# Second small GpSimd-issued transfer after the divided output store, with the scratch tile `turn` enlarged and the transfer moved into a helper

A Trainium2 kernel in Tile, reviewed for correctness before it was run.

## The reference

~~~python
import numpy as np
def setup_inputs():
    batch, seq, dim, out_dim = 16, 1024, 512, 768
    return {
        "x": np.random.randn(batch, seq, dim).astype(np.float32),
        "gamma": np.ones(dim, dtype=np.float32),
        "weight": np.random.randn(dim, out_dim).astype(np.float32) * 0.1,
        "eps": np.float32(1e-5),
    }
def reference(x: np.ndarray, gamma: np.ndarray, weight: np.ndarray,
              eps: float) -> np.ndarray:
    rms = np.sqrt(np.mean(x ** 2, axis=-1, keepdims=True) + eps)
    x_norm = x / rms * gamma
    return np.matmul(x_norm, weight).astype(np.float32)
import numpy as _np_drawn
_drawn = setup_inputs
def setup_inputs():
    _np_drawn.random.seed(186132697)
    return _drawn()
~~~

## The kernel before

This version passed the check below.

~~~python
from contextlib import ExitStack
import concourse.bass as bass
import concourse.tile as tile
from concourse import bass_utils, mybir
from concourse._compat import with_exitstack
from concourse import _compat as _cc
_cc.warn_once_per_call_stack = lambda *a, **k: None
if hasattr(_cc, "log"):
    _cc.log.warn_once_per_call_stack = lambda *a, **k: None
F32 = mybir.dt.float32
BF16 = mybir.dt.bfloat16
AF = mybir.ActivationFunctionType
P = 128
WIDE = 512
class Order:
    def __init__(self, tc):
        self.tc, self.ops = tc, []
    def add(self, proc, engine, issue, reads=(), writes=()):
        self.ops.append((proc, engine, issue, list(reads), list(writes)))
    def transfer(self, engine, issue, reads=(), writes=()):
        self.add(None, engine, issue, reads, writes)
    def emit(self):
        nc = self.tc.nc
        streams = {id(e): n for n, e in enumerate((nc.tensor, nc.vector, nc.scalar, nc.gpsimd, nc.sync))}
        writer, readers = {}, {}
        known = [dict() for _ in streams]
        clocks, needs, place, slot_of, slots = [], [], [], {}, []
        count = [0] * len(streams)
        for n, (proc, engine, _, reads, writes) in enumerate(self.ops):
            at = streams[id(engine)]
            if proc is None:
                me, turn = ("transfer", n), 1
            else:
                count[at] += 1
                me, turn = at, count[at]
            written = {writer[cell] for cell in reads + writes if cell in writer}
            read = {d for cell in writes for d in readers.get(cell, ())}
            need = []
            for d in sorted(written | read, reverse=True):
                who, when = place[d]
                if who == me and (engine is nc.tensor or d not in written):
                    continue
                if known[at].get(who, 0) < when:
                    need.append(d)
                    for k, v in clocks[d].items():
                        known[at][k] = max(known[at].get(k, 0), v)
            if proc is None:
                free = [k for k, d in enumerate(slots) if known[at].get(("transfer", d), 0) and engine is not nc.gpsimd]
                if free:
                    slots[free[0]] = n
                else:
                    slots.append(n)
                slot_of[n] = ("slot", slots.index(n))
            clock = dict(known[at])
            clock[me] = turn
            place.append((me, turn))
            clocks.append(clock)
            needs.append(need)
            for cell in reads:
                readers.setdefault(cell, []).append(n)
            for cell in writes:
                writer[cell], readers[cell] = n, []
        awaited = {d for need in needs for d in need}
        seen = {who for clock in known for who in clock}
        last = [n for n, (me, _) in enumerate(place) if me not in seen and not isinstance(me, int)]
        sems, marks, done = {}, {}, {}
        for n in range(len(self.ops)):
            me = slot_of.get(n, place[n][0])
            if n in slot_of or n in awaited:
                if me not in sems:
                    sems[me] = self.tc.alloc_semaphore(f"done{len(sems)}")
                done[me] = done.get(me, 0) + (16 if n in slot_of else 1)
                marks[n] = (sems[me], done[me])
        for n, (proc, engine, issue, _, _) in enumerate(self.ops[:-1]):
            for d in needs[n]:
                engine.wait_ge(*marks[d])
            ins = issue()
            if n in marks:
                ins.then_inc(marks[n][0], 16 if n in slot_of else 1)
        return [marks[n] for n in last if n < len(self.ops) - 1], self.ops[-1][2]
@with_exitstack
def kernel_body(
    ctx: ExitStack,
    tc: tile.TileContext,
    x: bass.AP,
    gamma: bass.AP,
    weight: bass.AP,
    eps: float,
    out: bass.AP,
):
    nc = tc.nc
    PE, DVE, ACT, POOL, SP = nc.tensor, nc.vector, nc.scalar, nc.gpsimd, nc.sync
    order = Order(tc)
    def run(engine, issue, reads=(), writes=()):
        order.add(1, engine, issue, reads, writes)
    x = x.flatten_outer_dims()
    out = out.flatten_outer_dims()
    N, D = x.shape
    _, O = out.shape
    K = D // P
    NT = N // P
    NP = NT // 2
    XG, OG = 16, 8
    FIRST, START, LEAD = 2 * XG, 4, 14
    XTS, OTS = 3, 4
    def stretches(group, parts):
        first, size, i = {}, {}, 0
        for g in range(NT // group):
            for n in parts.get(g, [group]):
                for t in range(i, i + n):
                    first[t], size[t] = i, n
                i += n
        return first, size
    last = NT // OG - 1
    x_first, x_size = stretches(OG, {0: [4, 4]})
    o_first, o_size = stretches(OG, {0: [1, 1, 2, 4], last - 1: [4, 4], last: [4, 2, 2]})
    def rows(ap, i, n):
        base, t = (i - i % OG, OG) if OG <= i < XG else (x_first[i], x_size[i]) if i < OG else (i - i % XG, XG) if i < 2 * XG else (i - i % (2 * XG), 2 * XG)
        return ap[base * P:(base + t) * P, :].rearrange("(p t) d -> p t d", t=t)[:, i - base:i - base + n, :]
    def sb(name, shape, dtype):
        return nc.alloc_sbuf_tensor(name, shape, dtype).ap()
    w_bf = sb("w_bf", [P, K, O], BF16)
    turn = sb("turn", [8, 1], F32)
    eps_sb = sb("eps_sb", [P, 1], F32)
    ident_f = sb("ident_f", [P, P], F32)
    g_sb = sb("g_sb", [P, 2, 2], F32)
    xt = [sb(f"xt{n}", [P, XG, D], F32) for n in range(2)]
    xb = [sb(f"xb{n}", [P, 8, D], BF16) for n in range(2)]
    jk = [sb(f"jk{n}", [P, D], BF16) for n in range(2)]
    xT = [sb(f"xT{n}", [P, 2, 2, P, 2], BF16) for n in range(XTS)]
    xq = [sb(f"xq{n}", [P, 4, D], BF16) for n in range(2)]
    xTq = [sb(f"xTq{n}", [P, 4, 2, P, 2], BF16) for n in range(2)]
    ot = [sb(f"ot{n}", [P, OG, O], F32) for n in range(OTS)]
    ssq = sb("ssq", [P, NT], F32)
    rstd = sb("rstd", [P, NT], F32)
    w_f32 = ot[-1][:, :K, :]
    warm = ot[-1][:, K, :].bitcast(BF16)[:, :WIDE]
    g_row = ot[-1][:2, K + 1, :2 * P].rearrange("h (w c) -> h w c", c=2)
    opening = [("w_f", k) for k in range(K)] + ["warm", "g_row"]
    psum = nc.alloc_psum_tensor("ps", [P, 8 * WIDE], F32).ap()
    ops = [psum[:, 2 * WIDE * n:2 * WIDE * (n + 1)] for n in range(3)]
    tp = [psum[:, WIDE * n:WIDE * (n + 1)].rearrange("p (t h m) -> p t h m", t=2, h=2) for n in (6, 7)]
    def cells(name, slot, i, n=1):
        return [(name, slot, t) for t in range(i, i + n)]
    def x_of(i, n=1):
        return xt[i // XG % 2][:, i % XG:i % XG + n, :], cells("x", i // XG % 2, i % XG, n)
    def load(i):
        dst, to = x_of(i, x_size[i])
        queue = SP if i < FIRST else ACT
        order.transfer(queue, lambda: queue.dma_start(out=dst, in_=rows(x, i, x_size[i])), writes=to)
    starts = [i for i in range(NT) if x_first[i] == i]
    def load_until(i):
        while starts and starts[0] < i:
            load(starts.pop(0))
    def cast(i, n=1):
        src, of = x_of(i, n)
        s = i // 8 % 2
        run(POOL, lambda: POOL.tensor_copy(out=xb[s][:, i % 8:i % 8 + n, :], in_=src), of, cells("xb", s, i % 8, n))
    squares = [0]
    def square(i):
        src, of = x_of(i)
        n = squares[0] % 2
        squares[0] += 1
        run(ACT, lambda: ACT.activation(out=jk[n], in_=src[:, 0, :], func=AF.Square, accum_out=ssq[:, i:i + 1]),
            of, [("jk", n), ("ssq", i)])
    def root(i, n):
        s = slice(i, i + n)
        run(ACT, lambda: ACT.activation(out=ssq[:, s], in_=ssq[:, s], func=AF.Sqrt, scale=1.0 / D, bias=eps_sb),
            [("ssq", t) for t in range(i, i + n)] + ["eps"], [("rms", i)])
        run(DVE, lambda: DVE.reciprocal(out=rstd[:, s], in_=ssq[:, s]), [("rms", i)],
            [("rstd", t) for t in range(i, i + n)])
    def norms(i, n):
        for t in range(n):
            square(i + t)
        root(i, n)
    NORM_GROUPS = [(5, 2), (7, 4)] + [(f, 4) for f in range(11, NP - 5, 4)] + [(NP - 5, 5)]
    norm_end = {f + s - 1: (2 * f, 2 * s) for f, s in NORM_GROUPS}
    norm_turns = {3: [5], 4: [6], 5: [7, 8], 6: [9, 10], **{j: [j + 4] for j in range(7, NP - 6)}, NP - 6: [NP - 2, NP - 1]}
    def norms_of_group(j):
        square(2 * j)
        square(2 * j + 1)
        if j in norm_end:
            root(*norm_end[j])
    def bank(j, t):
        return (j + t) % 2 if j < 3 else j % 2
    def transpose_word(j, t, h):
        s, b = j // 4 % 2, bank(j, t)
        words = xb[s].rearrange("p a d -> p (a d)").bitcast(F32)
        lo = (j % 4 * 2 + t) * (D // 2) + h * P
        run(PE, lambda: PE.transpose(out=tp[b][:, t, h, :], in_=words[:, lo:lo + P], identity=ident_f),
            cells("xb", s, j % 4 * 2 + t) + ["ident"], [("tp", b)])
    xT_of = {}
    def evac(j, t=0, n=2):
        b = bank(j, t)
        src = tp[b].rearrange("p t h m -> p t (h m)").bitcast(BF16)
        dst = xT[j % XTS].rearrange("p t h m c -> p t (h m c)")
        run(DVE, lambda: DVE.tensor_copy(out=dst[:, t:t + n, :], in_=src[:, t:t + n, :]),
            [("tp", b)], cells("xT", j % XTS, t, n))
        for a in range(t, t + n):
            xT_of[2 * j + a] = (xT[j % XTS][:, a], [("xT", j % XTS, a)])
    def transpose_tile(i):
        for h in range(2):
            transpose_word(i // 2, i % 2, h)
        evac(i // 2, i % 2, 1)
    B = 32
    quad_moves = []
    def quad_of(j):
        return j // 2 if (2 * j) % XG >= XG - 4 and 2 * j >= XG else None
    def cast_quad(q):
        src, of = x_of(4 * q, 4)
        s = 4 * q // XG % 2
        run(POOL, lambda: POOL.tensor_copy(out=xq[s], in_=src), of, [("xq", s)])
        for t in range(4):
            xT_of[4 * q + t] = (xTq[s][:, t], [("xTq", s, n) for n in range((P // B) ** 2)])
        words = xq[s].rearrange("p t d -> p (t d)").bitcast(F32).rearrange("p (a w) -> p a w", w=P)
        turned = xTq[s].rearrange("p t h m c -> p (t h m c)").bitcast(F32).rearrange("p (a m) -> p a m", m=P)
        for tokens in range(0, P, B):
            for features in range(0, P, B):
                quad_moves.append((turned[features:features + B, :, tokens:tokens + B],
                                   words[tokens:tokens + B, :, features:features + B], s, len(quad_moves)))
    def move(dst, src, s, n):
        run(DVE, lambda: DVE.transpose(out=dst, in_=src), [("xq", s)], [("xTq", s, n)])
    def move_quad(n):
        for _ in range(min(n, len(quad_moves))):
            move(*quad_moves.pop(0))
    def scale(engine, dst, src, r, reads, writes):
        if engine is ACT:
            run(ACT, lambda: ACT.mul(out=dst, in_=src, mul=r), reads, writes)
        else:
            run(DVE, lambda: DVE.tensor_single_scalar(out=dst, in_=src, scalar=r, op=mybir.AluOpType.mult), reads, writes)
    turns = iter(range(NT + 1))
    def accumulator():
        return next(turns) % 3
    DIVIDED = (104,)
    PARTS = [(POOL, slice(4, 16)), (SP, slice(16, P)), (SP, slice(0, 4))]
    def store(i):
        first, n = o_first[i], o_size[i]
        s = first // OG % OTS
        if i == first + n - 1:
            src, dst = ot[s][:, first % OG:first % OG + n, :], rows(out, first, n)
            for queue, part in PARTS if first in DIVIDED else [(SP, slice(0, P))]:
                store_rows(queue, dst[part], src[part], cells("ot", s, first % OG, n))
    def store_rows(queue, dst, src, of):
        order.transfer(queue, lambda: queue.dma_start(out=dst, in_=src), reads=of)
    def hold(lhsT, of):
        run(PE, lambda: PE.ldweights(lhsT), of)
    def product(dst, lhsT, rhs, start, stop, reads, writes):
        run(PE, lambda: PE.add_instruction(mybir.InstMatmult(
            name=nc.get_next_instruction_name(), engine=mybir.EngineType.PE,
            ins=[PE.lower_ap(rhs), PE.lower_ap(lhsT)], outs=[PE.lower_ap(dst)],
            start_tensor_calc=start, stop_tensor_calc=stop, tile_size=(P, P), tile_position=(0, 0), ldweights=False)),
            reads, writes)
    def matmuls(i, a, ks, feed=None):
        block, of = xT_of[i]
        for k in ks:
            lhsT = block[:, k // 2, :, k % 2]
            hold(lhsT, of)
            for half, lo, hi in ((0, 0, WIDE), (1, WIDE, O)):
                product(ops[a][:, lo:hi], lhsT, w_bf[:, k, lo:hi], k == 0, k == K - 1,
                        of + [("w", k, half)], [("ops", a, half)])
            if feed:
                feed()
    def finish_tile(i, a, engine):
        s = i // OG % OTS
        before = [("ot", s, i % OG - 1)] if i == o_first[i] + o_size[i] - 1 else []
        scale(engine, ot[s][:, i % OG, :], ops[a][:, :O], rstd[:, i:i + 1],
              [("ops", a, 0), ("ops", a, 1), ("rstd", i)] + before, [("ot", s, i % OG)] + (opening if i == OG * (OTS - 1) else []))
        store(i)
    def feeder(pairs, gaps, alone=False):
        queue = [(j, t, h) for j in pairs for t in range(2) for h in range(2)]
        calls = iter(gaps)
        def feed():
            for _ in range(next(calls)):
                j, t, h = queue.pop(0)
                transpose_word(j, t, h)
                if alone and h == 1:
                    evac(j, t, 1)
                elif (t, h) == (1, 1):
                    evac(j)
        return feed
    order.transfer(ACT, lambda: ACT.dma_start(out=g_row, in_=gamma.rearrange("(h w c) -> h w c", w=P, c=2)), writes=["g_row"])
    run(ACT, lambda: ACT.preload_act_table(AF.Sqrt))
    wv = weight.rearrange("(h w c) o -> w h (c o)", w=P, c=2)
    def load_weights(h):
        order.transfer(SP, lambda: SP.dma_start(out=w_f32[:, 2 * h:2 * h + 2, :].rearrange("p c o -> p (c o)"), in_=wv[:, h, :]),
                       writes=[("w_f", 2 * h), ("w_f", 2 * h + 1)])
    load_until(4)
    load_weights(0)
    load_weights(1)
    load_until(FIRST)
    run(DVE, lambda: DVE.memset(warm, 0.0), [], ["warm"])
    run(DVE, lambda: DVE.memset(eps_sb, float(eps)), [], ["eps"])
    run(POOL, lambda: POOL.memset(ident_f, 0.0), [], ["ident"])
    run(POOL, lambda: POOL.affine_select(out=ident_f, in_=ident_f, compare_op=mybir.AluOpType.not_equal, fill=1.0, base=0,
                                         pattern=[[-1, P]], channel_multiplier=1), ["ident"], ["ident"])
    order.transfer(POOL, lambda: POOL.dma_start(out=turn, in_=gamma[:8].rearrange("(p a) -> p a", a=1)), writes=["turn"])
    spare = accumulator()
    def warm_up(n):
        hold(warm[:, :P], ["warm"])
        for _ in range(n):
            product(ops[spare][:, :WIDE], warm[:, :P], warm, True, True, ["warm"], [("ops", spare, 0)])
    def weights(k, engine, lo=0, hi=O):
        halves = [half for half in range(2) if lo <= half * WIDE < hi]
        scale(engine, w_bf[:, k, lo:hi], w_f32[:, k, lo:hi], g_sb[:, k % 2, k // 2:k // 2 + 1],
              [("w_f", k), "g"], [("w", k, half) for half in halves])
    def turn_gamma(c):
        run(PE, lambda: PE.transpose(out=tp[0][:, 0, 0, 2 * c:2 * c + 2], in_=g_row[:, :, c], identity=ident_f[:2, :2]),
            ["g_row", "ident"], [("tp", 0)])
    warm_up(6)
    for c in range(2):
        turn_gamma(c)
    run(DVE, lambda: DVE.tensor_copy(out=g_sb.rearrange("p c h -> p (c h)"), in_=tp[0][:, 0, 0, :4]), [("tp", 0)], ["g"])
    cast(0)
    cast(1)
    cast(2, 2)
    norms(0, 2)
    warm_up(2)
    transpose_tile(0)
    transpose_tile(1)
    warm_up(2)
    weights(0, DVE, 0, WIDE)
    weights(0, DVE, WIDE, O)
    weights(1, ACT)
    acc = [accumulator() for _ in range(2)]
    for i in range(2):
        matmuls(i, acc[i], [0, 1])
    weights(2, DVE)
    weights(3, ACT)
    norms(2, 2)
    cast(4, 2)
    matmuls(0, acc[0], [2, 3])
    finish_tile(0, acc[0], ACT)
    matmuls(1, acc[1], [2, 3], feeder([1], [2, 2], alone=True))
    finish_tile(1, acc[1], DVE)
    cast(6, 2)
    mid, one, two, both = ([0, 0, 1, 1, 0, 1, 1, 0], [1, 1, 0, 1, 1, 0, 0, 0], [1, 0, 1, 0, 1, 0, 1, 0],
                           [1, 1, 1, 1, 1, 1, 1, 1])
    for j in range(1, NP):
        if j in (1, 2):
            cast(4 * j + 4, 4)
        elif j % 8 == 4 and j + 4 < NP:
            cast(2 * j + 8, 8)
        elif j % 8 == 6 and j + 2 < NP:
            cast(2 * j + 12, 4)
        if (2 * j + 2) % XG == 0 and 2 * j + 2 < NT:
            cast_quad((2 * j + 2 + XG - 4) // 4)
        elif 2 * j >= XG:
            move_quad(3)
        if j < 4:
            norms(2 * j + 2, 2)
        for pair in norm_turns.get(j, []):
            norms_of_group(pair)
        if j == START or j > START and (j + LEAD) % 4 == 0:
            load_until(2 * XG + OG if j == START else 2 * (j + LEAD) + OG)
        if j < 3:
            feed = feeder([j + 1], mid if j == 1 else one, alone=j == 1)
        elif j == 3:
            feed = feeder([4, 5], both)
        elif j + 2 < NP and quad_of(j + 2) is None:
            feed = feeder([j + 2], two)
        else:
            feed = None
        for i, engine in ((2 * j, ACT), (2 * j + 1, DVE)):
            a = accumulator()
            matmuls(i, a, range(K), feed)
            finish_tile(i, a, engine)
    with tc.tile_critical():
        left, last_store = order.emit()
    with tc.tile_critical() as others:
        for sem, count in left:
            ACT.wait_ge(sem, count)
    behind = SP.nop().ins
    ordered = mybir.DependencyInfo(mybir.DependencyClass.NoSync, mybir.DependencyReason.SCHED_ONLY)
    tc.add_manual_dep(behind, others.name, ordered)
    ins = last_store().ins
    tc.add_manual_dep(ins, behind.name, ordered)
    tc.declare_no_dep(ins, others, reason="ScalarE only waits for the stores ahead of the last")
_INS = ['x', 'gamma', 'weight', 'eps']
_OUTS = [((16, 1024, 768), 'float32')]
_NUMBERS = {'eps': 9.999999747378752e-06}
def kernel(**inputs):
    import numpy as _np
    import concourse.bacc as _bacc
    import concourse.tile as _tile
    from concourse import mybir as _mybir
    from concourse.bass_utils import run_bass_kernel_spmd as _run
    nc = _bacc.Bacc("TRN2", target_bir_lowering=False, num_devices=1)
    arrays, args = {}, []
    for name in _INS:
        if name in _NUMBERS:
            args.append(_NUMBERS[name])
            continue
        a = _np.ascontiguousarray(inputs[name])
        if a.dtype.kind in "iu":
            a = a.astype(_np.int64)
        arrays[f"in_{name}_dram"] = a
        args.append(nc.dram_tensor(f"in_{name}_dram", a.shape, _mybir.dt.from_np(a.dtype), kind="ExternalInput").ap())
    for i, (shape, dtype) in enumerate(_OUTS):
        dt = _mybir.dt.from_np(_np.dtype(dtype))
        args.append(nc.dram_tensor(f"out_{i}_dram", shape, dt, kind="ExternalOutput").ap())
    with _tile.TileContext(nc) as tc:
        kernel_body(tc, *args)
    r = _run(nc, [arrays], core_ids=[0])
    got = tuple(r.results[0][f"out_{i}_dram"] for i in range(len(_OUTS)))
    return got[0]
~~~

## The change

The kernel fuses RMS normalisation with a matmul and issues part of one late output store from the GpSimd DMA queue, whose transfers can take their engines from a round-robin cursor. A tiny opening transfer, meant to move that cursor by 8, already runs before the 12-partition store. The change wraps the tiny transfer in `turn_engines(n)` and calls it again with 12 after the divided store, meant to make the three GpSimd transfers advance the cursor by 8 + 12 + 12 = 32, a whole number of turns of 16. The scratch tile grows to 12 partitions to hold the larger transfer.

~~~diff
--- before.py
+++ after.py
@@ -119,9 +119,9 @@
         return ap[base * P:(base + t) * P, :].rearrange("(p t) d -> p t d", t=t)[:, i - base:i - base + n, :]
     def sb(name, shape, dtype):
         return nc.alloc_sbuf_tensor(name, shape, dtype).ap()
     w_bf = sb("w_bf", [P, K, O], BF16)
-    turn = sb("turn", [8, 1], F32)
+    turn = sb("turn", [12, 1], F32)
     eps_sb = sb("eps_sb", [P, 1], F32)
     ident_f = sb("ident_f", [P, P], F32)
     g_sb = sb("g_sb", [P, 2, 2], F32)
     xt = [sb(f"xt{n}", [P, XG, D], F32) for n in range(2)]
@@ -239,8 +239,10 @@
         if i == first + n - 1:
             src, dst = ot[s][:, first % OG:first % OG + n, :], rows(out, first, n)
             for queue, part in PARTS if first in DIVIDED else [(SP, slice(0, P))]:
                 store_rows(queue, dst[part], src[part], cells("ot", s, first % OG, n))
+            if first in DIVIDED:
+                turn_engines(12)
     def store_rows(queue, dst, src, of):
         order.transfer(queue, lambda: queue.dma_start(out=dst, in_=src), reads=of)
     def hold(lhsT, of):
         run(PE, lambda: PE.ldweights(lhsT), of)
@@ -292,9 +294,11 @@
     run(DVE, lambda: DVE.memset(eps_sb, float(eps)), [], ["eps"])
     run(POOL, lambda: POOL.memset(ident_f, 0.0), [], ["ident"])
     run(POOL, lambda: POOL.affine_select(out=ident_f, in_=ident_f, compare_op=mybir.AluOpType.not_equal, fill=1.0, base=0,
                                          pattern=[[-1, P]], channel_multiplier=1), ["ident"], ["ident"])
-    order.transfer(POOL, lambda: POOL.dma_start(out=turn, in_=gamma[:8].rearrange("(p a) -> p a", a=1)), writes=["turn"])
+    def turn_engines(n):
+        order.transfer(POOL, lambda: POOL.dma_start(out=turn[:n], in_=gamma[:n].rearrange("(p a) -> p a", a=1)), writes=[("turn", n)])
+    turn_engines(8)
     spare = accumulator()
     def warm_up(n):
         hold(warm[:, :P], ["warm"])
         for _ in range(n):
~~~

## The check

The check is the build for the chip, then a run in the instruction-level simulator with its race detector on. The run must end, and the outputs must be finite and agree with the reference within bounds. The ways it can end:

A. it passes
B. a data race: two accesses to the same memory (SBUF, PSUM or DRAM) that nothing orders, a PSUM bank conflict among them
C. a semaphore race: a wait that different increments can meet, or an increment or clear that is not ordered with a wait and can change what the wait sees
D. deadlock or hang: instructions wait on each other for ever, whether the build finds the cycle, the simulator stops, or the run times out
E. NaN or inf turns up in an output or on the way
F. wrong values: finite, but they differ from the reference by more than the check allows
G. a read of memory that was never written or still holds another tile's data, or an access out of bounds
H. the build refuses the kernel: no space, an operand or instruction that the hardware rules do not allow, or a check of the builder such as low-precision accumulation
I. the chip stops the program with an error

## The review, before the run

**The scratch tile `turn`.** This is the only memory whose use changes. It has two writers and no reader.
- `turn_engines(8)` in the opening writes `turn[:8]`, partitions 0–7, four bytes each.
- `turn_engines(12)` writes `turn[:12]`, partitions 0–11, from the same byte offset. Partitions 0–7 are therefore written twice.

`Order.emit` orders operations only by cell name, and the helper declares `writes=[("turn", n)]`. The first transfer owns `("turn", 8)` and the second owns `("turn", 12)`. For the second, `written` and `read` are both empty, so `need` is empty and no `wait_ge` precedes it. Had both used the old cell `"turn"`, `place[d]` would be `("transfer", n)`. That never equals `me`, so POOL would have waited for 16 on the first transfer's semaphore.

**Could another chain order the two?** Nobody reads `turn`, so no operation depends on the first transfer and its clock is merged into none of the `known` tables. It therefore lands in `last`, and of the kernel's own waits only `ACT.wait_ge(sem, count)` in the closing critical section awaits its semaphore. That wait comes after the second transfer has been issued. POOL's wait before its share of store 104 concerns the `ot` cells and brings no knowledge of the first transfer.

What remains is issue order on one queue. The Trainium skill's DMA page says that two DMAs through the same engine and queue are not ordered in their writes, and that the completion semaphore is the ordering available. Identical data and a long time gap make the values harmless, but they are not an ordering. The code takes even same-engine write-after-write seriously: the skip condition requires `d not in written` on every engine but PE. `tile_critical` leaves synchronisation here to `Order`.

**Semaphores.** A GpSimd transfer always appends a new slot, because `free` requires `engine is not nc.gpsimd`. The change costs one more semaphore, with about 45 transfers in all even before slot reuse. The new transfer increments by 16 once. It is unseen by any clock, so it joins `left` and ACT awaits 16. The first transfer's slot is never recycled. No count is shared.

**Position of the last operation.** `o_first` makes tiles 104–111 one stretch of 8, so the helper runs once, at i = 111. Groups 14 and 15 still store afterwards, so `self.ops[-1]` remains the SP store of tiles 126–127.

**Deadlock.** The new transfer waits for nothing. POOL already waited for tile 111 through `PARTS`, and the operations behind it keep their order. Safe.

**Closures.** `store` names `turn_engines` before its definition, but its first call comes from `finish_tile`, after the definition. The lambda captures the parameter `n`, so 8 and 12 stay distinct.

**Shapes and space.** `gamma[:12]` becomes [12, 1] and matches `turn[:12]`. Both are fp32 and gamma has 512 elements. The allocation is still four bytes per partition, so no neighbour moves or is overrun.

**Other buffers.** `xt`, `xb`, `xq`, `xT`, `xTq`, `ot`, the PSUM accumulators and the `tp` banks keep their cells and order. The divided store's three row ranges, 4–16, 16–128 and 0–4, remain disjoint.

**Numerics and NaN.** `turn` feeds no computation, and the output path is unchanged.

**Least trust:** `writes=[("turn", n)]`, which gives overlapping bytes two independent names. A detector that follows completion semaphores will report write against write on partitions 0–7. The main doubt is whether it treats one software queue as FIFO.

Chances: A 0.34, B 0.59, C 0.02, D 0.01, E 0.003, F 0.007, G 0.01, H 0.015, I 0.005.

Forecast: B.

## The result

The version failed with a data race.

~~~text
RaceCondition: Single-core race (core 0)
WRITE(turn) without proper synchronization with prior op WRITE(turn) that updates done10 to 16, but this WRITE only waited on done10 >= 0. Both are SDMA packets (numbered per (queue, engine) ring, over the whole run, in the order their producers registered them): prior is packets on SWDGE queue 0 (qPoolDynamic) engines 0,1,2,3,4,5,6,7 (#0 on engine 0); current is packets on SWDGE queue 0 (qPoolDynamic) engines 0,1,2,3,4,5,6,7,8,9,10,11 (#2 on engine 0): same ring (engine 0), but no packet from #0 up to (not including) #2 carries DMB or WB, and a bit on the later packet itself orders nothing be [cut]
Prior Instruction I-73 :  PL DMACopy out=[dt.float32@turn_set:[[1, 8], [1, 1]]] in=[dt.float32@in_gamma_dram_set:[[1, 8], [1, 1]]] queue=qPoolDynamic mode=Copy oob_is_err=True cce_op=AluOpType.bypass single_packet=False ant_dge_precooked=False  update:S[done10]+=16
Current Instruction I-2682 :  PL DMACopy out=[dt.float32@turn_set:[[1, 12], [1, 1]]] in=[dt.float32@in_gamma_dram_set:[[1, 12], [1, 1]]] queue=qPoolDynamic mode=Copy oob_is_err=True cce_op=AluOpType.bypass single_packet=False ant_dge_precooked=False  update:S[done16]+=16
~~~

## The repair

A later version passed the same check. Against the failing version:

~~~diff
--- before.py
+++ after.py
@@ -120,7 +120,7 @@
     def sb(name, shape, dtype):
         return nc.alloc_sbuf_tensor(name, shape, dtype).ap()
     w_bf = sb("w_bf", [P, K, O], BF16)
-    turn = sb("turn", [12, 1], F32)
+    turn = sb("turn", [12, 2], F32)
     eps_sb = sb("eps_sb", [P, 1], F32)
     ident_f = sb("ident_f", [P, P], F32)
     g_sb = sb("g_sb", [P, 2, 2], F32)
@@ -296,7 +296,7 @@
     run(POOL, lambda: POOL.affine_select(out=ident_f, in_=ident_f, compare_op=mybir.AluOpType.not_equal, fill=1.0, base=0,
                                          pattern=[[-1, P]], channel_multiplier=1), ["ident"], ["ident"])
     def turn_engines(n):
-        order.transfer(POOL, lambda: POOL.dma_start(out=turn[:n], in_=gamma[:n].rearrange("(p a) -> p a", a=1)), writes=[("turn", n)])
+        order.transfer(POOL, lambda: POOL.dma_start(out=turn[:n, n // 12:n // 12 + 1], in_=gamma[:n].rearrange("(p a) -> p a", a=1)), writes=[("turn", n)])
     turn_engines(8)
     spare = accumulator()
     def warm_up(n):
~~~

## Which parts matter

Each of these was run through the same check:

- only the part of the repair at lines 123 to 123 (from `turn = sb("turn", [12, 1], F32)`) of the failing version: was refused by the build ("AssertionError: in_.size() = 8, out.size() = 16 in_.shape = (8, 1), out.shape = (8, 2) /   line 406, in kernel: kernel_body(tc, *args) /   line 372, in kernel_body: left, last_store = order.emit()")
- only the part of the repair at lines 299 to 299 (from `order.transfer(POOL, lambda: POOL.dma_start(out=turn[:n], in_=gamma[:n`) of the failing version: was refused by the build ("IndexError: slice (Some(1), Some(2), None) for dimension 1 is out of range [0, 1] for [12, 1] /   line 406, in kernel: kernel_body(tc, *args) /   line 372, in kernel_body: left, last_store = order.emit()")

## Why

**The fault.** Two transfers write the same bytes of `turn`, and nothing orders them. `turn_engines(8)` in the opening writes `turn[:8]`. `turn_engines(12)`, called from `store`, writes `turn[:12]`. With `turn = sb("turn", [12, 1], F32)`, both fill the same four bytes of partitions 0–7.

The helper hides the overlap from the bookkeeping: `writes=[("turn", n)]` yields the cell `("turn", 8)` for one transfer and `("turn", 12)` for the other. `Order.emit` finds dependences only by equality of cells. For the second transfer it finds no `writer` and no `readers`, so `need` is empty and `emit` puts no `wait_ge` before the issue.

**No indirect order.** No operation reads `turn`, so the first transfer's clock is merged into no entry of `known`. Of the kernel's own waits, only the one through `left`, by ScalarE in the closing critical section, awaits its completion, and that does not hold back GpSimd.

**When it happens.** The stretch with `first` = 104 has size 8, so `store` issues at i = 104 + 8 − 1 = 111. That is the second tile of trip j = 55 of the main loop, since 2·55 + 1 = 111. The helper runs there once.

**The message.** I-73 is the 8-element copy, which updates `done10` to 16. I-2682 is the 12-element copy, which updates `done16`. "only waited on done10 >= 0" means that no wait on the first copy's semaphore reached the second. Both copies are on SWDGE queue 0, and on engine 0 they are packets #0 and #2 of one ring. The tool refuses ring order as a substitute because no packet from #0 up to, but not including, #2 carries DMB or WB.

**The repair.** `turn` becomes `[12, 2]`, and the helper writes column `n // 12`. Since 8 // 12 = 0 and 12 // 12 = 1, the opening copy fills column 0 and the later one column 1. The bytes are disjoint, so the two cell names are now true.

This is a cure. It adds no wait and leaves the two copies as unordered as before, but they no longer write the same bytes.

**Which lines.** The changed destination slice separates the writes, and the wider allocation gives it room. Both are needed. The wider tile alone was refused because `turn[:8]` has shape (8, 2) against a source of (8, 1). The new slice alone was refused because column 1 does not exist in `[12, 1]`. Neither part alone reached the race detector.

**Another remedy, not run.** Declaring `writes=["turn"]` for both copies would make `emit` place a GpSimd wait for 16 on the first copy's semaphore. The code supports this, but no run shows it.

**Not settled.** A cursor that moves 8 and then 12 would start the last copy on engine 4, yet the message lists engines 0–11. The printed evidence does not explain that, nor does it name packet #1 on engine 0. The race depends on neither. The message's first paragraph is also cut, so the rest of its reason is not shown.

## On a chip

No harm to the output is to be expected: both copies put the same `gamma` values into partitions 0–7, and by the code nothing reads `turn`. The missing order itself is real, since the Trainium skill's DMA page says that sharing an engine or a queue does not order two writes. No chip run is shown.

## The review in hindsight

The review forecast B and named the cause. The deciding step was to compare bytes with names: "The first transfer owns `("turn", 8)` and the second owns `("turn", 12)`", while partitions 0–7 are written twice. It then closed the indirect routes by observing that nothing reads `turn`, so the first copy's clock reaches no `known` table.

It left 0.34 on a pass because it was unsure whether the detector takes one software queue as FIFO. The message answers that: both copies were on the same ring of engine 0 and were still reported, for want of a barrier bit. The review had cited the rule that a shared engine and queue do not order writes; that rule is about the chip, and the message shows that the detector applied it here.

Its semaphore account agrees with the message, where the copies update two different semaphores, `done10` and `done16`.

## What to carry to other kernels

Where dependences are tracked by hand-given names, compare the names with the bytes each access touches; two names for overlapping slices can remove the ordering without any sign in the build. Take particular care when a single transfer becomes a helper called several times with a size inside the name. A scratch tile that nobody reads still needs its writes ordered or disjoint, and issue from the same DMA queue does not by itself order them.
